# A change to a kernel

A Trainium2 kernel in Tile. Each change is traced through the code before it is run; then its result is given, and at the end why.

## The inputs

From the reference program:

~~~python
D_MODEL = 1024
BATCH = 1
SEQ = 512
DEPTH = 1
GRID_W = 64
CTX_LEN = 256
EPS = 1e-6
N_MOD = 6
HG_HEADS = 8
HG_DK = 128
HG_DV = 128
HG_WIDTH = HG_HEADS * HG_DK
HG_CHUNK = 32
CONV_WIDTH = D_MODEL
CONV_K = 3
N_HEADS = 16
N_KV_HEADS = 4
HEAD_DIM = 64
GQA_GROUP = N_HEADS // N_KV_HEADS
ATTN_WIDTH = N_HEADS * HEAD_DIM
KV_WIDTH = N_KV_HEADS * HEAD_DIM
Q_BLOCK = 128
ROPE_THETA = 10000.0
ATTN_SCALE = HEAD_DIM ** -0.5
N_BRANCHES = 3
IN_SPLITS = (HG_WIDTH,) * 5 + (CONV_WIDTH,) * 3 + (ATTN_WIDTH, KV_WIDTH, KV_WIDTH) + (D_MODEL,) * N_BRANCHES
IN_WIDTH = 5 * HG_WIDTH + 3 * CONV_WIDTH + ATTN_WIDTH + 2 * KV_WIDTH + N_BRANCHES * D_MODEL
N_EXPERTS = 16
EXPERT_FF = 1024
CAPACITY_FACTOR = 2
kernel_name = 'hybrid_diffusion_hgrn2_conv_gqa_ecmoe'
_drawn_inputs = setup_inputs
def setup_inputs(seed: int = 0) -> dict:
    key = jax.random.key(seed)
    ks = jax.random.split(key, 23)
    def nrm(k, shape, scale):
        return jax.random.normal(k, shape, jnp.float32) * scale
    return {
        'x': nrm(ks[0], (BATCH, SEQ, D_MODEL), 1.0),
        'c': nrm(ks[1], (BATCH, D_MODEL), 1.0),
        'ctx': nrm(ks[2], (BATCH, CTX_LEN, D_MODEL), 1.0),
        'c_ctx': nrm(ks[3], (D_MODEL,), 1.0),
        'ada_w': nrm(ks[4], (DEPTH, D_MODEL, N_MOD * D_MODEL), 0.5 * D_MODEL ** -0.5),
        'ada_b': nrm(ks[5], (DEPTH, N_MOD * D_MODEL), 0.02),
        'norm1_g': 1.0 + nrm(ks[6], (DEPTH, D_MODEL), 0.1),
        'norm2_g': 1.0 + nrm(ks[7], (DEPTH, D_MODEL), 0.1),
        'w_in': nrm(ks[8], (DEPTH, D_MODEL, IN_WIDTH), D_MODEL ** -0.5),
        'hg_lb_logits': nrm(ks[9], (DEPTH, 2, HG_WIDTH), 1.0),
        'hg_norm_g': 1.0 + nrm(ks[10], (DEPTH, HG_WIDTH), 0.1),
        'conv_w': nrm(ks[11], (DEPTH, CONV_K, CONV_WIDTH), CONV_K ** -0.5),
        'q_norm_g': 1.0 + nrm(ks[12], (DEPTH, HEAD_DIM), 0.1),
        'k_norm_g': 1.0 + nrm(ks[13], (DEPTH, HEAD_DIM), 0.1),
        'w_proj_a': nrm(ks[14], (DEPTH, HG_WIDTH, D_MODEL), HG_WIDTH ** -0.5),
        'w_proj_b': nrm(ks[15], (DEPTH, CONV_WIDTH, D_MODEL), CONV_WIDTH ** -0.5),
        'w_proj_c': nrm(ks[16], (DEPTH, ATTN_WIDTH, D_MODEL), ATTN_WIDTH ** -0.5),
        'w_out': nrm(ks[17], (DEPTH, D_MODEL, D_MODEL), D_MODEL ** -0.5),
        'router_w': nrm(ks[18], (DEPTH, D_MODEL, N_EXPERTS), D_MODEL ** -0.5),
        'w_gate': nrm(ks[19], (DEPTH, N_EXPERTS, D_MODEL, EXPERT_FF), D_MODEL ** -0.5),
        'w_up': nrm(ks[20], (DEPTH, N_EXPERTS, D_MODEL, EXPERT_FF), D_MODEL ** -0.5),
        'w_down': nrm(ks[21], (DEPTH, N_EXPERTS, EXPERT_FF, D_MODEL), EXPERT_FF ** -0.5),
        'final_norm_g': 1.0 + nrm(ks[22], (D_MODEL,), 0.1),
    }
def setup_inputs(seed=0):
    import zlib
    import numpy as np
    out = dict(_drawn_inputs(seed))
    spreads = {}
    factors = {'ctx': 7.296,
     'c_ctx': 3.165,
     'norm2_g': 3.078,
     'hg_norm_g': 4.908,
     'q_norm_g': 8.0,
     'k_norm_g': 8.0}
    for name, (base, spread) in spreads.items():
        noise = np.random.default_rng([zlib.crc32(name.encode()), seed]).standard_normal(out[name].shape)
        drawn = base * np.exp(spread * noise) if base else spread * noise
        out[name] = jnp.asarray(drawn.astype(out[name].dtype))
    for name, factor in factors.items():
        out[name] = (out[name] * factor).astype(out[name].dtype)
    return out
~~~

## The kernel

This version passes the check below. Parts that the changes do not touch are left out, as marked.

~~~python
from contextlib import ExitStack
import numpy as np
import concourse.bass as bass
import concourse.tile as tile
from concourse import mybir
F32 = mybir.dt.float32
F32R = mybir.dt.float32r
U8 = mybir.dt.uint8
AF = mybir.ActivationFunctionType
OP = mybir.AluOpType
AX = mybir.AxisListType
PSUM = bass.MemoryType.PSUM
D = 1024
S = 512
CT = 256
NT = CT + S
KC = D // 128
HEADS = 8
EPS = 1e-6
W_Q, W_ZF, W_ZB, W_I, W_G, W_P5, W_P6, W_P7 = (i * 1024 for i in range(8))
W_AQ = 8192
W_AK = 9216
W_AV = 9472
W_GATE = 9728
NE = 16
CAP = 64
RING = 20
LASTC = ((0, 256), (256, 256), (512, 256), (768, 128), (896, 128))
WARM = (0, 0, 2, 2, 2, 1, 1, 1)
WEND = 2
LATE = 2
ORDER = ("r6 r7 r8 r9 r10 r11 r12 r13 r19 a0 r0 r1 r2 r4 r18 r3 r5 r14 r15 r16 r17 b2 b0 b1").split()
MANUAL = {mybir.EngineType.SP, mybir.EngineType.PE}
NRAW = 2
AFTER = 2
LAG = 3
STEP = (7.0, 4.3)
AHEAD = 300
PTS = 6
def body(tc, x, ctx, cvec, ada_w, ada_b, ada_b0, n1g, n2g, hgn, convw, qg, kg, fng, w_in, w_pa, w_pb, w_pc, w_out,
# ... lines 41 to 43 left out
    def opn(name, side="left", space=None, bufs=1, **kw):
        e = ExitStack()
        if space is None:
            p = e.enter_context(tc.tile_pool(name=name, bufs=bufs, side=side, **kw))
        else:
            p = e.enter_context(tc.tile_pool(name=name, bufs=bufs, space=space, **kw))
        es.push(lambda *a, e=e: e.close())
        return p, e
    const, const_e = opn("const")
    ident = const.tile([128, 128], F32, name="ident")
    identr = const.tile([128, 128], F32R, name="identr")
    eps = const.tile([128, 1], F32, name="eps")
    idle = const.tile([128, 1], F32, name="idle")
    ones = const.tile([128, 128], F32, name="ones")
    gfc = const.tile([128, KC], F32, name="gfc")
    sc0 = const.tile([128, KC], F32, name="sc0")
    iota = const.tile([128, 68], F32, name="iota")
    vecs = const.tile([128, 8, 8], F32, name="vecs")
    ab = const.tile([128, 2, 2, 8], F32, name="ab")
    ab2 = const.tile([128, 2, 8], F32, name="ab2")
    adab = const.tile([128, 2, 8], F32, name="adab")
    sel = const.tile([128, NE], F32, name="sel")
    rt = const.tile([128, KC, NE], F32, name="rt")
    sso = const.tile([128, HEADS, 4], F32, name="sso")
    ps, ps_e = opn("ps", space=PSUM, bufs=2)
    def preload(sums):
        act.activation(idle, sums, AF.Sqrt)
    def split(hi, lo, src):
        act.activation(hi, src, AF.Copy)
        dve.tensor_sub(lo, src, hi)
# ... lines 74 to 85 left out
    ws, ws_e = opn("ws", bufs=2)
    oTp, oT_e = opn("oTp")
    oK = oTp.tile([128, 4, D], F32, name="oK")
    hlp, hl_e = opn("hlp")
    hH = hlp.tile([128, KC, S], F32R, name="hH")
    hL = hlp.tile([128, KC, S], F32R, name="hL")
    hcp, hc_e = opn("hcp")
    cH = hcp.tile([128, KC, CT], F32R, name="cH")
    cL = hcp.tile([128, KC, CT], F32R, name="cL")
    st, st_e = opn("st", side="right")
    cs = st.tile([128, KC, 2], F32, name="cs")
    sp.dma_start(cs, cvec)
    sc = st.tile([128, KC, 32], F32, name="sc")
    dve.memset(sc, 0.0)
    sg0 = st.tile([128, KC, 2], F32, name="sg0")
# ... lines 101 to 103 left out
    xin = st.tile([128, 6, D], F32, name="xin")
# ... lines 105 to 107 left out
    def wraw():
        return ws.tile([128, 2048], F32, name="raw", bufs=NRAW)
    ss = st.tile([128, 6], F32, name="ss")
    xnT = st.tile([128, KC, NT], F32, name="xnT")
    for t in range(6):
        junk = st.tile([128, D], F32, name="junk")
# ... lines 114 to 121 left out
    def adaw():
        turn[0] ^= 1
        return st.tile([128, 2048], F32, name="adaw", bufs=2) if turn[0] else wraw()
    def modulation(c):
# ... lines 126 to 129 left out
        p = ps.tile([128, 512], F32, name="d")
# ... lines 131 to 134 left out
        m = st.tile([128, 256], F32, name="mod", bufs=2)
# ... lines 136 to 142 left out
    def every2(v, k):
        o = k // 2 * 256 + k % 2
        return v[:, o:o + 255:2]
    def wblock(src, c0, n=256):
        raw = ws.tile([128, KC, n], F32, name="raw", bufs=NRAW)
        load = sp.dma_start(raw, src[:, c0:c0 + n].rearrange("(k p) n -> p k n", p=128))
        last_w.append(load)
        wh = ws.tile([128, KC, n], F32R, name="wh")
        wl = ws.tile([128, KC, n], F32R, name="wl")
        split(wh, wl, raw)
        return wh, wl
    def mm3_steps(p, lh, ll, rh, rl):
        for k in range(KC):
            pe.matmul(p, lh(k), rh(k), start=k == 0, stop=False)
            pe.matmul(p, lh(k), rl(k), start=False, stop=False)
            pe.matmul(p, ll(k), rh(k), start=False, stop=k == KC - 1)
            yield
    def mm3(*a):
        for _ in mm3_steps(*a):
            pass
    def cols(w, i):
        return (lambda k: w[0][:, k, i * 128:(i + 1) * 128]), (lambda k: w[1][:, k, i * 128:(i + 1) * 128])
    def lat_T(w, i, act_h=None, act_l=None):
        p = ps.tile([128, 512], F32, name="d")
        a, b = act_h if act_h is not None else hH, act_l if act_l is not None else hL
        mm3(p, *cols(w, i), lambda k: a[:, k], lambda k: b[:, k])
        return p
    def lat_T_steps(w, i):
        p = ps.tile([128, 512], F32, name="d")
        for _ in mm3_steps(p, *cols(w, i), lambda k: hH[:, k], lambda k: hL[:, k]):
            yield 2
        return p
    def ctx_T_steps(w, i):
        p = ps.tile([128, 512], F32, name="d")
        for _ in mm3_steps(p[:, :CT], *cols(w, i), lambda k: cH[:, k], lambda k: cL[:, k]):
            yield 1
        return p
    def tok(w, t, p):
        for _ in tok_steps(w, t, p):
            pass
    def tok_steps(w, t, p):
        h, l, o = (cH, cL, t * 128) if t < 2 else (hH, hL, (t - 2) * 128)
        return mm3_steps(p, lambda k: h[:, k, o:o + 128], lambda k: l[:, k, o:o + 128],
            lambda k: w[0][:, k], lambda k: w[1][:, k])
    pc, pc_e = opn("pc", space=PSUM, bufs=3)
    turns = 0
    for t0, n in ((0, 2), (2, 2), (4, 2)):
        for k in range(0, KC, 2):
            pt = pc.tile([128, 2, 2, 128], F32, name=("mi", "lv")[turns % 2])
# ... lines 192 to 200 left out
    pi = [pc.tile([128, 512], F32, name=n) for n in ("mi", "lv") for _ in range(3)]
    def first_block(k):
        for t in range(6):
            h_, l_, o = (cH, cL, t * 128) if t < 2 else (hH, hL, (t - 2) * 128)
            hs, ls = h_[:, k, o:o + 128], l_[:, k, o:o + 128]
            q = pi[t][:, :256]
            pe.matmul(q, hs, w[0][:, k], start=k == 0, stop=False)
            pe.matmul(q, hs, w[1][:, k], start=False, stop=False)
            pe.matmul(q, ls, w[0][:, k], start=False, stop=k == KC - 1)
    for k in range(KC):
# ... lines 211 to 213 left out
        for hi, lo, o, n, r in ((hH, hL, CT, S, 0), (cH, cL, 0, CT, 1)):
            hf = st.tile([128, S], F32, name="hf", bufs=4)
# ... lines 216 to 228 left out
    bT = bp.tile([128, KC, S], F32, name="bT")
    hg, hg_e = opn("hg", side="right", reuse_waits="tile")
    mkf = hg.tile([128, 8, 128], F32, name="mkf")
    sp.dma_start(mkf, masks_d)
    masks = hg.tile([128, 8, 128], U8, name="masks")
    pool.tensor_copy(masks, mkf)
    def hgrn_head(h, v, tt, kk, qq, qs):
        A = hg.tile([128, 4, 128], F32, name="A", bufs=2)
        ksum = hg.tile([128, S + 2], F32, name="kc", bufs=2)[:, 0:S]
        pool.tensor_add(ksum, kk[:, 0, CT:], kk[:, 1, CT:])
        p = pc.tile([128, 4, 128], F32, name="lv")
# ... lines 240 to 244 left out
        W = S
        qo = qq.offset
        for lv in range(7):
            m = 1 << lv
            def pairs(ap):
                return ap.rearrange("p (n two m) -> p n two m", two=2, m=m)
            kc = hg.tile([128, S + 2], F32, name="kc", bufs=2)[:, 0:S]
# ... lines 252 to 254 left out
            p = pc.tile([128, 4, 128], F32, name="lv")
# ... lines 256 to 276 left out
        for i0 in (0, 5):
            for j0, n in ((0, 4), (4, 1)):
                seg = order[i0 + j0:i0 + j0 + n]
                pk = pc.tile([128, 4, 128], F32, name="mi")
                for i, (d, c) in enumerate(seg):
                    pe.transpose(pk[:, i], kk[:, d, c * 128:(c + 1) * 128], ident)
                kt = hg.tile([128, 4, 128], F32, name="kt", bufs=1)
                act.activation(kt[:, :n], pk[:, :n], AF.Copy)
                pv = pc.tile([128, 4, 128], F32, name="mi")
                for i, (d, c) in enumerate(seg):
                    pe.matmul(pv[:, i], kt[:, i], v[:, c], start=True, stop=True)
                for i, (d, c) in enumerate(seg):
                    sn = hg.tile([128, 128], F32, name=f"S{d}", bufs=5)
# ... lines 290 to 298 left out
        po = pc.tile([128, 4, 128], F32, name="mi")
# ... lines 300 to 305 left out
        for c in range(4):
            jk = hg.tile([128, 128], F32, name="jk")
# ... lines 308 to 310 left out
    def pump(cost, every):
        due[0] += cost / every
        while due[0] >= 1.0 and chains:
            due[0] -= 1.0
            if next(chains[0], "end") == "end":
                chains.pop(0)
        due[0] = min(due[0], 1.0)
    def dense_head(h):
        r, i = divmod(h, 2)
        if i == 0:
            vs = [hg.tile([128, 6, 128], F32, name="v", bufs=3) for _ in range(2)]
            values_of[h], values_of[h + 1] = vs
            if r:
                w = wblock(w_in, W_I + r * 256)
                for t in range(0, 6, 2):
                    p = ps.tile([128, 2, 256], F32, name="d")
# ... lines 327 to 335 left out
        tt = hg.tile([128, 2, NT], F32, name="tt", bufs=3)
        kk = hg.tile([128, 2, NT], F32, name="kk", bufs=3)
        qq = hg.tile([128, 2, S], F32, name="qq", bufs=3)
# ... lines 339 to 348 left out
        qs = hg.tile([128, S], F32, name="qs", bufs=1)
# ... lines 350 to 357 left out
    def conv6(i, w):
        for c in range(2):
            p = yield from lat_T_steps(w, c)
            act.activation(bT[:, 2 * i + c], p, AF.Copy)
    def conv7(i, w, tmp, tag, bufs):
        for c in range(2):
            k = 2 * i + c
            p = yield from lat_T_steps(w, c)
            u = tmp.tile([128, S + 2], F32, name=tag, bufs=bufs)
            pool.memset(u[:, 0:1], 0.0)
            pool.memset(u[:, S + 1:S + 2], 0.0)
            dve.tensor_mul(u[:, 1:S + 1], p, bT[:, k])
            dve.tensor_scalar(bT[:, k], u[:, 0:S], vecs[:, 3, k:k + 1], None, op0=OP.mult)
            for j in (1, 2):
                dve.scalar_tensor_tensor(bT[:, k], u[:, j:j + S], vecs[:, 3 + j, k:k + 1], bT[:, k],
                                         op0=OP.mult, op1=OP.add)
    def conv5(i, w):
        for c in range(2):
            p = yield from lat_T_steps(w, c)
            dve.tensor_mul(bT[:, 2 * i + c], p, bT[:, 2 * i + c])
    def conv_items(i, tmp, tag, bufs):
        return [(W_P6 + i * 256, lambda w: conv6(i, w)), (W_P7 + i * 256, lambda w: conv7(i, w, tmp, tag, bufs)),
                (W_P5 + i * 256, lambda w: conv5(i, w))]
    class Filler:
        def __init__(self, items):
            self.items, self.cur, self.credit = list(items), None, 0.0
            self.w = wblock(w_in, self.items[0][0])
        def fill(self, amount):
            self.credit += amount
            while self.credit > 0 and (self.cur or self.items):
                if self.cur is None:
                    c0, fn = self.items.pop(0)
                    if c0 is None:
                        self.cur = fn()
                    else:
                        w = self.w
                        rest = [c for c, _ in self.items if c is not None]
                        self.w = wblock(w_in, rest[0]) if rest else None
                        self.cur = fn(w)
                try:
                    self.credit -= next(self.cur)
                except StopIteration:
                    self.cur = None
        def total(self):
            return sum(33 if c0 is not None else 3 for c0, _ in self.items)
        def drain(self):
            self.fill(1e9)
    early = Filler(conv_items(0, hg, "kc", 2) + conv_items(1, hg, "kc", 2))
    while chains:
        early.fill(1)
        pump(1, STEP[1])
    act.activation(sso, sso, AF.Sqrt, scale=1.0 / 128, bias=eps)
    dve.reciprocal(sso, sso)
    early.drain()
    hg_e.close()
    pc_e.close()
    cb, cb_e = opn("cb", side="right", reuse_waits="tile")
    cT = cb.tile([128, KC, S], F32, name="cT")
    kv, kv_e = opn("kv", side="right", reuse_waits="tile")
    kn = kv.tile([128, 6, 4, 64], F32, name="kn")
    va = kv.tile([128, 6, 256], F32, name="va")
    ropeq = kv.tile([128, 4, 4, 32], F32, name="ropeq")
    kt_, kt_e = opn("ktmp", side="right", reuse_waits="tile")
    cst = kt_.tile([128, 2, 4, 32], F32, name="cst")
    gq = kt_.tile([128, 64], F32, name="gq")
    gk = kt_.tile([128, 64], F32, name="gk")
    ropek = kt_.tile([128, 4, 4, 32], F32, name="ropek")
    act.dma_start(cst[:, 0], cos_d)
    act.dma_start(cst[:, 1], sin_d)
    act.dma_start(gq, bass.AP(tensor=qg.tensor, offset=qg.offset, ap=[[0, 128], [1, 64]]))
    act.dma_start(gk, bass.AP(tensor=kg.tensor, offset=kg.offset, ap=[[0, 128], [1, 64]]))
    dve.tensor_scalar(gq, gq, 0.125, None, op0=OP.mult)
    for tab, g in ((ropeq, gq), (ropek, gk)):
        for i, (cs_i, par) in enumerate(((0, 0), (1, 1), (1, 0), (0, 1))):
            dve.tensor_mul(tab[:, i], cst[:, cs_i], g[:, None, par::2].to_broadcast([128, 4, 32]))
    w = wblock(w_in, W_AK)
    kf = kt_.tile([128, 6, 4, 64], F32, name="kf")
    ssk = kt_.tile([128, 6, 4], F32, name="ssk")
    for t in range(0, 6, 2):
        p = ps.tile([128, 2, 256], F32, name="d")
        tok(w, t, p[:, 0])
        tok(w, t + 1, p[:, 1])
        act.activation(kf[:, t:t + 2].rearrange("p t h d -> p t (h d)"), p, AF.Copy)
        sq = kt_.tile([128, 2, 4, 64], F32, name="sq", bufs=2)
        act.activation(sq.rearrange("p t h d -> p t (h d)"), p, AF.Square)
        dve.tensor_reduce(ssk[:, t:t + 2], sq, axis=AX.X, op=OP.add)
    act.activation(ssk, ssk, AF.Sqrt, scale=1.0 / 64, bias=eps)
    dve.reciprocal(ssk, ssk)
    def rope(out_v, in_v, tab, nt, tmp, nh=4):
        shape = [128, nt, nh, 32]
        x1, x2 = in_v[:, :, :, 0::2], in_v[:, :, :, 1::2]
        tb = [tab[:, i][:, :, None, :].to_broadcast(shape) for i in range(4)]
        ta = [tmp.tile(shape, F32, name=f"rope{i}") for i in range(4)]
        dve.tensor_mul(ta[0], x1, tb[0])
        pool.tensor_mul(ta[1], x2, tb[1])
        dve.tensor_sub(out_v[:, :, :, 0:32], ta[0], ta[1])
        dve.tensor_mul(ta[2], x1, tb[2])
        pool.tensor_mul(ta[3], x2, tb[3])
        dve.tensor_add(out_v[:, :, :, 32:64], ta[2], ta[3])
    dve.tensor_mul(kf, kf, ssk[:, :, :, None].to_broadcast([128, 6, 4, 64]))
    for par in range(2):
        dve.tensor_mul(kn[:, 0:2, :, par * 32:par * 32 + 32], kf[:, 0:2, :, par::2],
                       gk[:, None, None, par::2].to_broadcast([128, 2, 4, 32]))
    rope(kn[:, 2:6], kf[:, 2:6], ropek, 4, kt_)
    w = wblock(w_in, W_AV)
    for t in range(0, 6, 2):
        p = ps.tile([128, 2, 256], F32, name="d")
        tok(w, t, p[:, 0])
        tok(w, t + 1, p[:, 1])
        act.activation(va[:, t:t + 2], p, AF.Copy)
    kt_e.close()
    hc_e.close()
    at, at_e = opn("at", side="right", reuse_waits="tile")
    psc, psc_e = opn("psc", space=PSUM, bufs=2)
    ksts, qsts, dens = {}, {}, {}
    def queries(g, w):
        kst = at.tile([128, 2, NT], F32R, name="kst", bufs=2)
        ksps = []
        for t0 in (0, 3):
            ksp = at.tile([128, 3, 2, 128], F32R, name="spl", bufs=2)
            src = kn[:, t0:t0 + 3, g, :]
            for r in range(2):
                act.activation(ksp[:, :, 0, r * 64:r * 64 + 64], src, AF.Copy)
                dve.tensor_sub(ksp[:, :, 1, r * 64:r * 64 + 64], src, ksp[:, :, 0, 0:64])
            ksps.append(ksp)
        qsps[g], qfs = [], []
        ssq = at.tile([128, 2, 2, 4], F32, name="ssq", bufs=2)
        def turn_keys(i):
            hl, j = divmod(i, 2)
            tp = psc.tile([128, 4, 128], F32R, name="tp")
            for t in range(3):
                pe.transpose(tp[:, t], ksps[j][:, t, hl], identr)
            act.activation(kst[:, hl, j * 384:j * 384 + 384], tp[:, 0:3].rearrange("p t c -> p (t c)").bitcast(F32),
                           AF.Copy)
        aside.extend([lambda i=i: turn_keys(i) for i in range(4)])
        for half in range(2):
            p = ps.tile([128, 2, 256], F32, name="d")
            for i in range(2):
                for _ in tok_steps(w, 2 + 2 * half + i, p[:, i]):
                    yield 1
            qf = at.tile([128, 2, 4, 64], F32, name="qf", bufs=2)
            qfs.append(qf)
            act.activation(qf.rearrange("p t h d -> p t (h d)"), p, AF.Copy)
            sq = at.tile([128, 2, 4, 64], F32, name="qsq")
            act.activation(sq.rearrange("p t h d -> p t (h d)"), p, AF.Square)
            dve.tensor_reduce(ssq[:, half], sq, axis=AX.X, op=OP.add)
        act.activation(ssq, ssq, AF.Sqrt, scale=1.0 / 64, bias=eps)
        dve.reciprocal(ssq, ssq)
        for half, qf in enumerate(qfs):
            dve.tensor_mul(qf, qf, ssq[:, half, :, :, None].to_broadcast([128, 2, 4, 64]))
            qo = at.tile([128, 2, 4, 64], F32, name="qsq")
            rope(qo, qf, ropeq[:, :, 2 * half:2 * half + 2], 2, at)
            qsp = at.tile([128, 2, 4, 128], F32R, name="spl", bufs=2)
            split(qsp[:, :, :, 0:64], qsp[:, :, :, 64:128], qo)
            qsps[g].append(qsp)
        ksts[g] = kst
    def turn_queries(g):
        qst = at.tile([128, 4, S], F32R, name="qst", bufs=2)
        def turn(half, hp):
            p = psc.tile([128, 4, 128], F32R, name="tp")
            for h2 in range(2):
                for t in range(2):
                    pe.transpose(p[:, 2 * h2 + t], qsps[g][half][:, t, 2 * hp + h2], identr)
            act.activation(qst[:, 2 * hp:2 * hp + 2, half * 256:half * 256 + 256],
                           p.rearrange("p (h t) c -> p h (t c)", t=2).bitcast(F32), AF.Copy)
            if half and hp:
                qsts[g] = qst
        aside.extend([lambda i=i: turn(i // 2, i % 2) for i in range(4)])
        return iter(())
    qsps, aside = {}, []
    units = [(g, hp, qt, hh) for g in range(4) for hp in range(2) for qt in range(4) for hh in range(2)]
    ev, pv, owed = {}, {}, []
    def scores(u):
        g, hp, qt, hh = units[u]
        if qt == 0 and hh == 0:
            dens[g, hp] = at.tile([128, 4, 2], F32, name="den", bufs=2)
        p = psc.tile([128, 2, 512], F32, name="sc")
        ql = qsts[g][:, 2 * hp + hh, qt * 128:qt * 128 + 128]
        for b, n in ((0, 512), (1, 256)):
            pe.matmul(p[:, b, :n], ql, ksts[g][:, 0, b * 512:b * 512 + n], start=True, stop=False)
            pe.matmul(p[:, b, :n], ql, ksts[g][:, 1, b * 512:b * 512 + n], start=False, stop=True)
        pf = p.rearrange("p a b -> p (a b)")[:, :NT]
        mx = at.tile([128, 1], F32, name="mx", bufs=4)
        dve.tensor_reduce(mx, pf, axis=AX.X, op=OP.max, negate=True)
        e = at.tile([128, NT], F32, name="e", bufs=2)
        act.activation(e, pf, AF.Exp, bias=mx, accum_out=dens[g, hp][:, qt, hh:hh + 1])
        ev[u] = e
    def turn_probs(u):
        e = ev.pop(u)
        pt = at.tile([128, 6, 128], F32, name="pt", bufs=PTS)
        for t0, n in ((0, 4), (4, 2)):
            tp = psc.tile([128, 4, 128], F32, name="tp")
            for t in range(n):
                pe.transpose(tp[:, t], e[:, (t0 + t) * 128:(t0 + t + 1) * 128], ident)
            if t0:
                dve.tensor_copy(pt[:, t0:t0 + n], tp[:, :n])
            else:
                act.activation(pt[:, t0:t0 + n], tp[:, :n], AF.Copy)
        pv[u] = pt
    def values(u):
        g, hp, qt, _ = units[u]
        av = psc.tile([128, 2, 128], F32, name="tp")
        for i, last in enumerate((u - 2, u)):
            pts = [pv.pop(last - 1), pv.pop(last)]
            for t in range(6):
                for hh in range(2):
                    pe.matmul(av[hh * 64:hh * 64 + 64, i], va[:, t, g * 64:g * 64 + 64], pts[hh][:, t],
                              start=t == 0, stop=t == 5)
        dve.tensor_copy(cT[:, 2 * g + hp, (qt - 1) * 128:(qt + 1) * 128], av.rearrange("p a b -> p (a b)"))
        if qt == 3:
            den = dens[g, hp]
            dve.reciprocal(den, den)
            rx = at.tile([128, 4, 2, 64], F32, name="rx")
            dve.tensor_copy(rx, den[:, :, :, None].to_broadcast([128, 4, 2, 64]))
            def divide():
                tp = psc.tile([128, 4, 128], F32, name="tp")
                for q in range(4):
                    pe.transpose(tp[:, q], rx[:, q].rearrange("p a b -> p (a b)"), ident)
                dve.tensor_mul(cT[:, 2 * g + hp], cT[:, 2 * g + hp], tp.rearrange("p a b -> p (a b)"))
            owed.append(divide)
    def q_items(g):
        return (W_AQ + g * 256, lambda w: queries(g, w)), (None, lambda: turn_queries(g))
    parts = []
    def early_part(c, w):
        it = c[1](w)
        parts.append(it)
        for _ in range(KC):
            yield next(it)
    def later_part():
        yield from parts.pop()
    c2, c3 = conv_items(2, at, "u", 1), conv_items(3, at, "u", 1)
    mm0, turn0 = q_items(0)
    first = Filler([mm0, c2[0], turn0])
    first.fill(33)
    for _ in range(4):
        first.fill(4)
        aside.pop(0)()
    first.drain()
    for _ in range(4):
        aside.pop(0)()
    fill_items = []
    for g, c in ((1, c2[1]), (2, c2[2]), (3, c3[0])):
        mm, turn = q_items(g)
        fill_items += [mm, (c[0], lambda w, c=c: early_part(c, w)), turn, (None, later_part)]
    fl = Filler(fill_items + c3[1:])
    def core(fn, u):
        with tc.high_priority(offset=AHEAD):
            fn(u)
    with tc.manual_schedule(engines=MANUAL):
        core(scores, 0)
        core(scores, 1)
        share = fl.total() / len(units)
        for u in range(len(units)):
            core(turn_probs, u)
            if u + 2 < len(units):
                while units[u + 2][0] not in qsts:
                    if aside:
                        aside.pop(0)()
                    fl.fill(1)
                core(scores, u + 2)
            fl.fill(share / 2)
            if owed:
                owed.pop()()
            elif aside:
                aside.pop(0)()
                fl.fill(1)
            if u % 4 == 0 and u:
                core(values, u - 1)
            fl.fill(share / 2)
        core(values, len(units) - 1)
        fl.fill(3)
        owed.pop()()
        fl.drain()
    at_e.close()
    kv_e.close()
    psc_e.close()
    pl, pl_e = opn("pl", space=PSUM, bufs=2)
    acp, ac_e = opn("acp", side="right", reuse_waits="tile")
    todo = [(g, k) for g in (1, 2) for k in range(KC)]
    accs = {}
    def by2(v):
        return v.rearrange("p (m q a) -> p m a q", q=128, a=2)
    def column(src, put, by=lambda v: v.rearrange("p (k q) -> p k q", q=128)):
        col = sgp.tile([128, KC], F32, name="col", bufs=2)
        for h in range(2):
            p = ps.tile([128, 512], F32, name="d")
            pe.matmul(p, ones, src[:, h * 512:(h + 1) * 512], start=True, stop=True)
            dg = sgp.tile([128, S], F32, name="sg").rearrange("p (k q) -> p k q", q=128)
            v = by(p)
            if len(v.shape) == 4:
                dve.tensor_mul(dg.rearrange("p (m a) q -> p m a q", a=2), v,
                               ident[:, None, None, :].to_broadcast([128, 2, 2, 128]))
            else:
                dve.tensor_mul(dg, v, ident[:, None, :].to_broadcast([128, 4, 128]))
            dve.tensor_reduce(col[:, 4 * h:4 * h + 4], dg, axis=AX.X, op=OP.add)
        put(col)
    def ada_more():
        if not todo:
            return
        g, k = todo.pop(0)
        w = wraw()
        sp.dma_start(w, ada_w[k * 128:(k + 1) * 128, g * 2048:(g + 1) * 2048])
        if k == 0:
            accs[g] = acp.tile([128, 2048], F32, name="acc")
            ab_r = acp.tile([1, 2048], F32, name="abr")
            act.dma_start(ab_r, ada_b[:, g].rearrange("o j n -> o (j n)"))
            dve.tensor_scalar(accs[g], w, sc0[:, k:k + 1], None, op0=OP.mult)
            dve.tensor_add(accs[g][0:1], accs[g][0:1], ab_r)
        else:
            dve.scalar_tensor_tensor(accs[g], w, sc0[:, k:k + 1], accs[g], op0=OP.mult, op1=OP.add)
        if k == KC - 1:
            lo, hi = accs[g][:, 0:1024], accs[g][:, 1024:2048]
            if g == 1:
                later.append(lambda: gate_rows(lo))
                later.append(lambda: column(hi, lambda p: dve.tensor_copy(ab2[:, 1], p), by2))
            else:
                later.append(lambda: column(lo, lambda p: dve.scalar_tensor_tensor(ab2[:, 0], p, 1.0, vecs[:, 1],
                                                                                  op0=OP.add, op1=OP.mult), by2))
                later.append(lambda: column(hi, lambda p: dve.tensor_copy(gfc, p)))
    def gate_rows(src):
        for h in range(2):
            p = ps.tile([128, 512], F32, name="d")
            pe.matmul(p, ones, src[:, h * 512:(h + 1) * 512], start=True, stop=True)
            act.activation(gb_a[:, h * 512:(h + 1) * 512], p, AF.Copy)
    later = []
    yp, y_e = opn("yp", reuse_waits="tile")
    y = yp.tile([128, KC, S], F32, name="y")
    brp, br_e = opn("brp", reuse_waits="tile", bufs=KC)
    sgp, sg_e = opn("sgp", reuse_waits="tile", bufs=2)
    gb_a = sgp.tile([128, D], F32, name="gb_a", bufs=1)
    def br_tiles(get):
        hs, ls = [], []
        for k in range(KC):
            h = brp.tile([128, S], F32R, name="brh")
            l = brp.tile([128, S], F32R, name="brl")
            split(h, l, get(k))
            hs.append(h)
            ls.append(l)
        return hs, ls
    def branch(b, w_p, get):
        hs = ls = None
        for j2 in range(4):
            wg = wblock(w_in, W_GATE + b * 1024 + j2 * 256)
            sgs = []
            for i in range(2):
                p = lat_T(wg, i)
                sg = sgp.tile([128, S], F32, name="sg")
                act.activation(sg, p, AF.Sigmoid)
                sgs.append(sg)
            if hs is None:
                hs, ls = br_tiles(get)
            wp = wblock(w_p, j2 * 256)
            ada_more()
            ada_more()
            for i in range(2):
                j = 2 * j2 + i
                p = ps.tile([128, 512], F32, name="d")
                mm3(p, *cols(wp, i), lambda k: hs[k], lambda k: ls[k])
                if b == 2:
                    dve.tensor_mul(y[:, j], p, sgs[i])
                else:
                    dve.tensor_mul(sgs[i], p, sgs[i])
                    pool.tensor_add(y[:, j], y[:, j], sgs[i])
            while later:
                later.pop(0)()
    branch(2, w_pc, lambda k: cT[:, k])
    branch(1, w_pb, lambda k: bT[:, k])
    ac_e.close()
    cb_e.close()
    b_e.close()
    xp, xp_e = opn("xp", side="right", reuse_waits="tile")
    x1 = xp.tile([128, 4, D], F32, name="x1")
    gsp, gs_e = opn("gsp", side="right", reuse_waits="tile")
    gs = gsp.tile([128, HEADS, S], F32, name="gs")
    for j2 in range(4):
        w = wblock(w_in, W_G + j2 * 256)
        for i in range(2):
            h = 2 * j2 + i
            p = lat_T(w, i)
            sg = sgp.tile([128, S], F32, name="sg")
            act.activation(sg, p, AF.Sigmoid)
            dve.tensor_mul(gs[:, h], sg, p)
    def a_lat(h):
        v = oK[:, :, h * 128:(h + 1) * 128]
        dve.tensor_mul(v, v, sso[:, h, :, None].to_broadcast([128, 4, 128]))
        p = pl.tile([128, 4, 128], F32, name="tp")
        for c in range(4):
            pe.transpose(p[:, c], v[:, c], ident)
        dve.scalar_tensor_tensor(gs[:, h], p.rearrange("p a b -> p (a b)"), vecs[:, 2, h:h + 1], gs[:, h],
                                 op0=OP.mult, op1=OP.mult)
        return gs[:, h]
    branch(0, w_pa, a_lat)
    pl_e.close()
    gs_e.close()
    wo, wo_e = opn("wo", side="right", reuse_waits="tile")
    def spread(col, dst, tmp):
        for h in range(2):
            p = ps.tile([128, 4, 128], F32, name="d")
            dg = tmp.tile([128, 4, 128], F32, name="oh", bufs=2)
            dve.tensor_mul(dg, ident[:, None, :].to_broadcast([128, 4, 128]),
                           col[:, 4 * h:4 * h + 4, None].to_broadcast([128, 4, 128]))
            for c in range(4):
                pe.matmul(p[:, c], ones, dg[:, c], start=True, stop=True)
            act.activation(dst[:, h * 512:(h + 1) * 512], p.rearrange("p a b -> p (a b)"), AF.Copy)
    ysplit = br_tiles(lambda k: y[:, k])
    ssp = wo.tile([128, 4, 4], F32, name="ssp")
    ss2 = xp.tile([128, 4], F32, name="ss2")
    facts = xp.tile([128, 4, NE + 2], F32, name="aff")
    aff = facts[:, :, :NE]
    dram, dram_e = opn("xd", space=bass.MemoryType.DRAM)
    xd = dram.tile([S, D], F32, name="xd")
    ra = wo.tile([128, KC, 32], F32, name="ra")
    dve.memset(ra, 0.0)
    dve.tensor_mul(ra[:, :, :NE], rt, ab2[:, 0, :, None].to_broadcast([128, KC, NE]))
    rk = wo.tile([128, NE, KC], F32, name="rk")
    dve.tensor_mul(rk, rt.rearrange("p k e -> p e k"), ab2[:, 1, None, :].to_broadcast([128, NE, KC]))
    rs = wo.tile([128, NE], F32, name="rs")
    dve.tensor_reduce(rs, rk, axis=AX.X, op=OP.add)
    rb = wo.tile([128, NE], F32, name="rb")
    pb = ps.tile([128, 512], F32, name="d")
    pe.matmul(pb[:, :NE], ones, rs, start=True, stop=True)
    dve.tensor_copy(rb, pb[:, :NE])
    pr_, pr_e = opn("pr", space=PSUM, bufs=1)
    lg = [pr_.tile([128, 2, 128], F32, name=f"lg{t}") for t in range(2)]
    pend = []
    def partial_logits(j2, t):
        tp = pr_.tile([128, 2, 2, 128], F32, name="tp", bufs=2)
        for kk in range(2):
            for i in range(2):
                pe.transpose(tp[:, kk, i], every2(x1[:, t + i], 2 * j2 + kk), ident)
        xT = wo.tile([128, 2, 2, 128], F32, name="xT", bufs=3)
        act.activation(xT, tp, AF.Copy)
        for kk in range(2):
            k = 2 * j2 + kk
            o = 32 * (k % 4)
            pe.matmul(lg[t // 2][o:o + 32], ra[:, k], xT[:, kk], start=k < 4, stop=k >= 4)
    for j2 in range(4):
        w = wblock(w_out, j2 * 256)
        cs_ = slice(j2 * 256, j2 * 256 + 256)
        xr = wo.tile([128, 4, 256], F32, name="xr", bufs=2)
        act.dma_start(xr, x[:, cs_].rearrange("(t p) n -> p t n", p=128))
        for t in range(0, 4, 2):
            p = ps.tile([128, 2, 256], F32, name="d")
            for i in range(2):
                o = (t + i) * 128
                mm3(p[:, i], lambda k: ysplit[0][k][:, o:o + 128], lambda k: ysplit[1][k][:, o:o + 128],
                    lambda k: w[0][:, k], lambda k: w[1][:, k])
            xt = wo.tile([128, 2, 256], F32, name="xt", bufs=2)
            dve.tensor_mul(xt, p, gb_a[:, None, cs_].to_broadcast([128, 2, 256]))
            dve.tensor_add(x1[:, t:t + 2, cs_], xt, xr[:, t:t + 2])
            if pend:
                partial_logits(*pend.pop())
            pend.append((j2, t))
            for i in range(2):
                jk = wo.tile([128, 256], F32, name="jk", bufs=2)
                act.activation(jk, x1[:, t + i, cs_], AF.Square, accum_out=ssp[:, t + i, j2:j2 + 1])
            if (j2, t) == (3, 0):
                preload(ssp[:, 0, 3:4])
    partial_logits(*pend.pop())
    for t in range(4):
        sp.dma_start(xd[t * 128:(t + 1) * 128], x1[:, t])
# ... lines 819 to 823 left out
    pl4 = pr_.tile([128, 4, NE], F32, name="tp", bufs=2)
    for t in range(2):
        lgs = wo.tile([128, 2, 128], F32, name="lgs", bufs=2)
# ... lines 827 to 839 left out
    slots = {f"r{i}": opn(f"r{i}", reuse_waits="tile")[0] for i in range(RING)}
    sm, sm_e = opn("sm", side="right", reuse_waits="tile")
    ma, ma_e = opn("ma", side="right", reuse_waits="tile")
    wsel = sm.tile([128, NE // 2], F32, name="wsel")
    norm = sm.tile([128, NE // 2], F32, name="norm")
    slot = sm.tile([128, 4, NE], F32, name="slot")
    mx = sm.tile([128, 4], F32, name="rmx")
    once = {"a": [], "b": []}
    for n, side in (("a0", "left"), ("b0", "right"), ("b1", "right"), ("b2", "right")):
        slots[n], e = opn(n, side=side, reuse_waits="tile")
# ... lines 850 to 866 left out
    def more(n):
        for src in wsrc[len(loaded):len(loaded) + n]:
            i = len(loaded)
            name = ORDER[i] if i < len(ORDER) else ring[(i - len(ORDER)) % RING]
            t = slots[name].tile(list(src.shape), F32, name="mw")
            sp.dma_start(t, src)
            if len(src.shape) == 2:
                t = t.rearrange("p (a f) -> p a f", a=2)
            loaded.append(t)
    def nxt():
        i = used[0]
        used[0] += 1
        free[0] += i >= len(ORDER) or ORDER[i][0] == "r"
        return loaded[i]
    def refill():
        more(free[0])
        free[0] = 0
# ... lines 884 to 891 left out
    pa = ps.tile([128, S], F32, name="d")
    for t in range(4):
        pe.transpose(pa[:NE, t * 128:(t + 1) * 128], aff[:, t], ident)
    rows = ma.tile([128, KC, 2 * CAP], F32, name="xT").rearrange("p k c -> p (k c)")
    wk, msk = rows[:NE, :S], rows[:NE, S:]
    dve.tensor_copy(wk, pa[:NE])
    one16 = ma.tile([128, 4, 2 * CAP], F32, name="ohs").rearrange("p t c -> p (t c)")[:NE]
    pool.memset(one16, 1.0)
    warm = ps.tile([128, S], F32, name="d")
    tops = [sm.tile([128, 8], F32, name=f"m8{i}") for i in range(CAP // 8)]
    for m8 in tops:
        pool.memset(m8, 0.0)
    def keep_warm(n, src):
        for _ in range(n):
            pe.matmul(warm[:8], src, x1[:, 0, :S], start=True, stop=True)
# ... lines 907 to 912 left out
    pos = ma.tile([128, 4, 2 * CAP], F32, name="oh", bufs=2).rearrange("p t c -> p (t c)")[:NE]
    dve.tensor_tensor_scan(pos, one16, msk, 0.0, OP.mult, OP.add)
    chosen = sm.tile([128, 4, NE], F32, name="chosen")
    p = ps.tile([128, 2, 4, NE], F32, name="d")
# ... lines 917 to 926 left out
    def one_hot(pr):
        e0 = 2 * pr
        ohf = ma.tile([128, 4, 2 * CAP], F32, name="oh", bufs=2)
        oh = ohf.bitcast(F32R)
        shape = [128, 4, 2, CAP]
        dve.tensor_tensor(oh.rearrange("p t (e c) -> p t e c", e=2), slot[:, :, e0:e0 + 2, None].to_broadcast(shape),
                          iota[:, None, None, 0:64].to_broadcast(shape), op=OP.is_equal)
        hot[pr] = oh, ohf
    def scaled(pr):
        ohs = ma.tile([128, 4, 2 * CAP], F32, name="ohs")
        dve.tensor_mul(ohs, hot[pr][1], ss2[:, :, None].to_broadcast([128, 4, 2 * CAP]))
        xs[pr] = ma.tile([128, KC, 2 * CAP], F32, name="xT"), ohs
    def evict(xT, p, k, on_act):
        if on_act:
            act.activation(xT[:, k], p, AF.Identity, scale=ab2[:, 0, k:k + 1], bias=ab2[:, 1, k:k + 1])
        else:
            dve.tensor_scalar(xT[:, k], p, ab2[:, 0, k:k + 1], ab2[:, 1, k:k + 1], op0=OP.mult, op1=OP.add)
    def pick(pr, k0, p, on_act):
        xT, ohs = xs[pr]
        n = p.shape[1]
        for i in range(n):
            for t in range(4):
                pe.matmul(p[:, i], every2(x1[:, t], k0 + i), ohs[:, t], start=t == 0, stop=t == 3)
        for i in range(n):
            evict(xT, p[:, i], k0 + i, on_act)
    def fetch(pr):
        xg = mb.tile([128, D], F32, name="hid")
        pool.indirect_dma_start(xg, None, xd, bass.IndirectOffsetOnAxis(ap=which.pop(pr), axis=0))
        dve.tensor_scalar(xg, xg, norm[:, pr:pr + 1], None, op0=OP.mult)
        fetched[pr] = xg
    def turn_rows(pr):
        xg = fetched.pop(pr)
        p = pm.tile([128, 2, 4, 128], F32, name="py")
        xT = ma.tile([128, KC, 2 * CAP], F32, name="xT")
        for k in range(KC):
            pe.transpose(p[:, k // 4, k % 4], every2(xg, k), ident)
        for k in range(4):
            evict(xT, p[:, 0, k], k, False)
            evict(xT, p[:, 1, k], k + 4, True)
        xs[pr] = xT, None
    def weights(pr):
        e0 = 2 * pr
        ohf = hot[pr][1]
        pw = ps.tile([128, NE + 2], F32, name="d")
        for t in range(4):
            pe.matmul(pw, ohf[:, t], facts[:, t], start=t == 0, stop=t == 3)
        if pr > 1:
            which[pr] = sm.tile([128, 1], mybir.dt.uint32, name="which", bufs=2)
# ... lines 975 to 979 left out
    def by_slot(pr):
        oT_t = mc.tile([128, S], F32R, name="ohT", bufs=2)
        tp = ps.tile([128, 4, 128], F32R, name="d")
        oh = hot.pop(pr)[0]
        for t in range(4):
            pe.transpose(tp[:, t], oh[:, t], identr)
        act.activation(oT_t, tp.rearrange("p a b -> p (a b)").bitcast(F32), AF.Copy)
        return oT_t
# ... lines 988 to 1000 left out
    def pair_chunks(kk, dst, src):
        wt = nxt(), nxt()
        for k2 in range(2):
            k = 2 * kk + k2
            for hf_ in range(2):
                for e in range(2):
                    pe.matmul(dst[64 * e:64 * e + 64, hf_], src[:, k, 64 * e:64 * e + 64],
                              wt[e][:, k2, hf_ * 512:hf_ * 512 + 512], start=k == 0, stop=k == KC - 1)
        refill()
    def early(k0):
        pick(0, k0, ps.tile([128, 2, 128], F32, name="d"), False)
# ... lines 1012 to 1016 left out
    waiting = None
    for pr in range(NE // 2):
        last = pr == NE // 2 - 1
        pg = pm.tile([128, 2, 512], F32, name="pg")
        pu = pm.tile([128, 2, 512], F32, name="pu")
        for kk in range(4):
# ... lines 1023 to 1031 left out
            if last and kk == 0:
                scatter(*waiting, 1, lambda t: ps.tile([128, 1, 512], F32, name="d"))
            if last and kk == LATE:
                n = len(loaded) - len(ORDER)
                vt, jk = [slots[ring[(n + i) % RING]].tile([128, 2, D], F32, name="mw") for i in range(2)]
# ... lines 1037 to 1048 left out
        hid = mb.tile([128, D], F32, name="hid")
        act.activation(hid, pg.rearrange("p a b -> p (a b)"), AF.Silu)
        dve.tensor_mul(hid, hid, pu.rearrange("p a b -> p (a b)"))
        if pr == 0:
            scaled(1)
            pn = pm.tile([128, 2, 4, 128], F32, name="py")
# ... lines 1055 to 1060 left out
        hT = mb.tile([128, KC, 128], F32, name="hT")
        for h4 in range(2):
            tp = ps.tile([128, 4, 128], F32, name="d")
# ... lines 1064 to 1067 left out
        if not last and waiting:
            scatter(*waiting, 2, lambda t: pm.tile([128, 2, 512], F32, name=("pg", "pu")[t // 2]))
# ... lines 1070 to 1072 left out
        py = pm.tile([128, 2, 512], F32, name="py")
# ... lines 1074 to 1077 left out
        if pr == 0:
# ... lines 1079 to 1081 left out
            acc = mc.tile([128, 4, D], F32, name="moe")
# ... lines 1083 to 1086 left out
        yt = mb.tile([128, D], F32, name="hid")
        yH = mb.tile([128, D], F32R, name="hT")
        yL = [mc.tile([128, 512], F32R, name="yL", bufs=2) for _ in range(2)]
        for hf_ in range(2):
            sl = slice(hf_ * 512, hf_ * 512 + 512)
            dve.tensor_scalar(yt[:, sl], py[:, hf_], wsel[:, pr:pr + 1], None, op0=OP.mult)
            split(yH[:, sl], yL[hf_], yt[:, sl])
        waiting = pr, turned.pop(pr), yH, yL
        if 0 < pr < NE // 2 - 2:
            fetch(pr + 2)
    oT_t = turned.pop(pr)
    sfp = sm.tile([128, 4, len(LASTC)], F32, name="sfp")
    sf = sm.tile([128, 4], F32, name="sf")
    yt = mb.tile([128, D], F32, name="hid")
    yH, yL = [mc.tile([128, 512], F32R, name="yL", bufs=2) for _ in range(2)]
    banks = (py[:, 0], pg[:, 0], pu[:, 0], py[:, 1], pg[:, 1])
    def column_block(cb):
        c0, n = LASTC[cb]
        sl = slice(c0, c0 + n)
        zl = slice(256 * (cb % 2), 256 * (cb % 2) + n)
        wt = (nxt(), nxt())
        for k in range(KC):
            for e in range(2):
                pe.matmul(banks[cb][64 * e:64 * e + 64, :n], hT[:, k, 64 * e:64 * e + 64], wt[e][:, k],
                          start=k == 0, stop=k == KC - 1)
        dve.scalar_tensor_tensor(yt[:, sl], banks[cb][:, :n], wsel[:, pr:pr + 1], gb_f[:, sl], op0=OP.mult, op1=OP.mult)
        split(yH[:, zl], yL[:, zl], yt[:, sl])
    def add_block(cb):
# ... lines 1115 to 1117 left out
        for t in range(0, 4, 2):
            p = ps.tile([128, 2, 256], F32, name="d")[:, :, :n]
# ... lines 1120 to 1144 left out
def layout(inp):
    f = {k: np.ascontiguousarray(np.asarray(v)) for k, v in inp.items()}
    def pp(v):
        return v.reshape(8, 128).T
# ... lines 1149 to 1182 left out
    a["iota_d"] = np.concatenate([np.tile(np.arange(1, 65), (128, 1)), np.arange(512).reshape(4, 128).T],
                                 axis=1).astype(np.float32)
    return {k: np.ascontiguousarray(v) for k, v in a.items()}
_ORDER = ["x", "ctx", "cvec", "ada_w", "ada_b", "ada_b0", "n1g", "n2g", "hgn", "convw", "qg", "kg", "fng", "w_in", "w_pa",
          "w_pb", "w_pc", "w_out", "router", "w_gate", "w_up", "w_down", "ident_d", "masks_d", "cos_d", "sin_d",
          "iota_d"]
def kernel(**inputs):
# ... lines 1190 to 1194 left out
    for n in _ORDER:
        arrays[f"in_{n}_dram"] = lay[n]
        args[n] = nc.dram_tensor(f"in_{n}_dram", lay[n].shape, mybir.dt.from_np(lay[n].dtype),
                                 kind="ExternalInput").ap()
    args["out"] = nc.dram_tensor("out_0_dram", (1, S, D), F32, kind="ExternalOutput").ap()
# ... lines 1200 to 1205 left out
~~~

## The check

Each version is built for the chip and then run in the instruction-level simulator with its race detector on. The run must end, and the outputs must be finite and agree with the reference within bounds. A version can fail by a data race, a semaphore race, a deadlock, NaN or inf, wrong values, a read of memory that it has not written, or a refusal by the build. The simulator fills memory that was never written with NaN and refuses most reads of bytes that still belong to an earlier tile. Tile gives a tile its slot at its first write; tiles of one tag take their slots in the order in which the code first writes them, while other ready work may be reordered; a deadlock over slots is found when the kernel is built.

## Change 1, to the kernel above

~~~diff
--- before.py
+++ after.py
@@ -593,8 +593,6 @@
         first.fill(4)
         aside.pop(0)()
     first.drain()
-    for _ in range(4):
-        aside.pop(0)()
     fill_items = []
     for g, c in ((1, c2[1]), (2, c2[2]), (3, c3[0])):
         mm, turn = q_items(g)
@@ -604,8 +602,13 @@
         with tc.high_priority(offset=AHEAD):
             fn(u)
     with tc.manual_schedule(engines=MANUAL):
+        for _ in range(4):
+            aside.pop(0)()
+            fl.fill(1)
         core(scores, 0)
+        fl.fill(4)
         core(scores, 1)
+        fl.fill(4)
         share = fl.total() / len(units)
         for u in range(len(units)):
             core(turn_probs, u)
~~~

### Trace

1. The hunks in order.
 - Hunk 1 removes four `aside.pop(0)()` calls after `first.drain()`. These are the four `turn` closures of group 0.
 - Hunk 2, inside `manual_schedule`, pops those four with `fl.fill(1)` after each, then adds `fl.fill(4)` after `core(scores, 0)` and after `core(scores, 1)`. Touched, among others: PSUM tags "tp", "sc" and "d"; SBUF tags "spl", "qst", "kst", "qf", "wh", "wl" and "raw"; the `aside` queue; and `share`, computed afterwards.

2. Contents of `aside`. The first `for _ in range(4)` loop takes the four `turn_keys` of group 0. `first.drain()` runs `turn_queries(0)`, which appends t0 to t3. Building `fl` calls only `wblock`. The new loop pops t0, and `fl.fill(1)` then starts `queries(1)`, which appends k0 to k3 behind t1, t2, t3. The next three pops are therefore t1, t2, t3. t3 has `half and hp` true and sets `qsts[0]` before `scores(0)` reads it. `ksts[0]` was set when `queries(0)` ended, so no lookup fails.

3. Does "spl" (bufs=2) lose group 0's queries? `queries(1)` allocates two `ksp` while t1 to t3 still have to read `qsps[0]`. The slot is taken at first write and released only after every accessor. So ksp 0 waits for t0 and t1, and ksp 1 for t2 and t3. The bytes stay safe.

4. Can that wait close a cycle? PE is manual: t0, matmul step, t1, step, t2, step, t3, step, scores 0. Those steps read `w`, `hH` and `hL` and write one "d" tile, never `ksp`. The `ksp` writers are ACT and DVE, which are not in `MANUAL`, so the t1 to t3 evictions may go ahead of them. There is no cycle. The "tp" tiles are evicted into qst(0), which has a free slot.

5. Weights. The first `fl.fill(1)` hands over queries(1)'s block and loads c2[1]'s into the slots of c2[0], whose matmuls were emitted by `first.drain()`. SP keeps the same load order.

6. A sharper question: the filler now runs ahead by 12 credits, and kst has bufs=2. kst(2) takes kst(0)'s slot, whose last reader is `scores(15)`, issued at u=13. If two `turn_keys` of group 2 came at u<=12, both "tp" slots would be held and the next "tp" user, at the latest `values(11)`, would block PE before `scores(15)`. This needs counting.

7. Credits. `total()` now omits the popped 33: 282-33=249, share 3.8906. Costs: queries 32, early part 8x2=16, later part 16. `turn_queries(1)` starts above 48 and `queries(2)` above 64.
 - Before the loop: 12. u=0 to 3 pop k0 to k3: 31.56.
 - u=4 to 7: 47.13. u=8 first half: 49.07, turns appended, t0 popped; end 52.02.
 - u=9 pops `owed` (from `values(7)`): 55.91. u=10 pops t1: 60.80. u=11 pops t2 and ends at 65.69, so `queries(2)` starts behind t3.
 - u=12 pops t3; u=13 pops k0 of group 2, after `core(scores, 15)`.
 All group 2 keys come after the reader that frees the slot. `qsts[1]` exists at u=14, so the while loop adds nothing.

8. Group 3 against kst(1), freed by `scores(31)` at u=29. Credits: u=16 90.14, u=17 owed 94.03, u=22 113.48 (above 112, turns appended), t0 at u=23, t1 at u=24, owed at u=25 (127.16). At u=26 the first half gives 129.1, `queries(3)` starts and t2 is popped; t3 at u=27, k0 at u=28. One key transpose precedes `scores(31)`. It holds one "tp". `values(27)` and `turn_probs(29)` need tiles one after another, and the second slot from the free pool serves them, each evicted by ACT or DVE independently of kst(3). Then `scores(31)` issues and kst(1) frees. The second key comes at u=29, after it. The old credits (share 4.406) also place k0 at u=28, so this overlap is not deeper than before.

9. "spl" for group 1: qsp waits for keys k0 to k3, popped by u=3; queries(1)'s 32 steps end after that. qst(2) starts at u=23, past u=13. qst(3) comes near u=37, past u=29. Both slots are free by then.

10. The tail. Before the last unit 12+249+24 aside credits exceed the real 256, and `fl.drain()` finishes anything left, so every conv item is emitted. Shapes, operands and pool sizes do not change; arithmetic is the same.

11. Weighing. The riskiest new access is the write of `ksp` into group 0's "spl" slots while t1 to t3 are pending, closed by release after all accessors and by FIFO `aside.pop(0)()`. The kst pacing also holds by count. No fault is found, and a pass is forecast.

Verdict before the run: it passes the check (chance of passing: 88 in 100).

### Result

The version passed the check. It also gave the right result on a Trainium2 chip.

## Why change 1 passed

A near version deadlocked:

~~~text
DeadlockException: Deadlock detected!
Tile u_6979 (needed by I-6980, InstMemset from kernel.py::367) is waiting for a slot of tag 'u' (without tag= or offset=, a tile's tag is its name) of pool 'at' (bufs=1); all of that tag's slots are held by u_6840.
Tile wh_6411 (needed by I-6413, InstActivation from kernel.py::72) is waiting for a slot of tag 'wh' (without tag= or offset=, a tile's tag is its name) of pool 'ws' (bufs=2); all of that tag's slots are held by wh_5761, wh_6054.
[cut]
~~~

From that version to this one:

~~~diff
--- before.py
+++ after.py
@@ -605,9 +605,9 @@
         for _ in range(4):
             aside.pop(0)()
-            fl.fill(2)
+            fl.fill(1)
         core(scores, 0)
         fl.fill(4)
         core(scores, 1)
-        fl.fill(3)
+        fl.fill(4)
         share = fl.total() / len(units)
         for u in range(len(units)):
~~~

The place that could most easily break is `kst` (bufs=2). Group 3's key evictions write `kst(3)` into `kst(1)`'s slot, which is freed only after its last reader, `core(scores, 31)`, issued at u=29. Each `turn_keys` issued earlier holds one of the two "tp" slots in `psc` until then.

In this version the filler starts with 12 credits and the share is 249/64 = 3.8906. `queries(3)` starts in u=26's first fill (129.1, above 128). The queue then pops t2 at u=26, t3 at u=27, k0 at u=28. One key precedes `scores(31)`, so one "tp" stays free.

The near version starts with 8+4+3 = 15 credits. Recounted, `queries(3)` starts at u=25 (129.2), t3 is popped at 26, k0 at 27, k1 at 28. Both "tp" slots wait on `kst(1)`; `values(27)` at u=28 needs a third, and manual PE order keeps `scores(31)` behind it.

The printed part of the message names only `u` and `wh`. By id spacing `wh_5761` is likely `queries(3)`'s block, whose matmuls never finish; the `u` line is likely Pool running ahead in `c3[1]`. The rule is that a slot is freed after all its accessors while PE keeps code order; it comes from the code and Tile's slot rules.

The trace in hindsight. The forecast was right. Steps 6 to 8 decided it: they name the cycle (two `turn_keys` holding both "tp" slots before the last scores that free `kst`) and count it. The recount agrees: 31.56 after u=3, 65.69 after u=11, 90.14 after u=16, 127.16 after u=25, k0 of group 3 at u=28. The old schedule, share 4.406, also gives u=28. The pass settles the doubt in step 8 whether one free "tp" slot is enough, and those of steps 3 and 4 about "spl". The trace did not say how thin the margin is: one more starting credit already brings k1 to u=28. No deciding step rests on left-out lines.

To carry over. When filler credits before a manually ordered PE loop change, recount at which unit each deferred transpose is popped, and check that fewer of them than the PSUM tag has slots come before the read that frees their destination.
